# A change to a kernel

A Trainium2 kernel in Tile. Each change is traced through the code before it is run; then its result is given, and at the end why.

## The inputs

From the reference program:

~~~python
D_MODEL = 1024
BATCH = 1
SEQ = 1024
DEPTH = 1
GRID_W = 64
CTX_LEN = 256
NA_HEADS = 8
NA_HEAD_DIM = 64
NA_WIN_H = 8
NA_WIN_W = 16
RET_HEADS = 4
RET_QK_DIM = 128
RET_V_DIM = 256
RET_CHUNK = 128
D_FF = int(math.ceil(8 * D_MODEL / 3 / 128)) * 128
CONV_W = 3
ROPE_BASE = 10000.0
EPS = 1e-6
NA_W = NA_HEADS * NA_HEAD_DIM
RET_QK_W = RET_HEADS * RET_QK_DIM
RET_V_W = RET_HEADS * RET_V_DIM
IN_SPLITS = [NA_W, NA_W, NA_W, RET_QK_W, RET_QK_W, RET_V_W, RET_V_W, D_MODEL, D_MODEL]
IN_COLS = sum(IN_SPLITS)
IN_OFFSETS = [int(o) for o in np.cumsum(IN_SPLITS)[:-1]]
kernel_name = "hybrid_natten_retention_convffn_dit"
_drawn_inputs = setup_inputs
def setup_inputs(seed: int = 0) -> dict:
    key = jax.random.key(seed)
    ks = jax.random.split(key, 20)
    def nrm(k, shape, s):
        return jax.random.normal(k, shape, jnp.float32) * s
    base_decay = jnp.asarray(np.log(1.0 - 2.0 ** (-5.0 - np.arange(RET_HEADS))), jnp.float32)
    return {
        "x": nrm(ks[0], (BATCH, SEQ, D_MODEL), 1.0),
        "c": nrm(ks[1], (BATCH, D_MODEL), 1.0),
        "ctx": nrm(ks[2], (BATCH, CTX_LEN, D_MODEL), 1.0),
        "c_ctx": nrm(ks[3], (D_MODEL,), 1.0),
        "w_ada": nrm(ks[4], (DEPTH, D_MODEL, 6 * D_MODEL), 0.5 * D_MODEL ** -0.5),
        "b_ada": nrm(ks[5], (DEPTH, 6 * D_MODEL), 0.01),
        "norm1_g": 1.0 + nrm(ks[6], (DEPTH, D_MODEL), 0.01),
        "w_in": nrm(ks[7], (DEPTH, D_MODEL, IN_COLS), D_MODEL ** -0.5),
        "na_rpb": nrm(ks[8], (DEPTH, NA_HEADS, 2 * NA_WIN_H - 1, 2 * NA_WIN_W - 1), 0.1),
        "ret_log_decay_fwd": base_decay[None] * (1.0 + nrm(ks[9], (DEPTH, RET_HEADS), 0.05)),
        "ret_log_decay_bwd": base_decay[None] * (1.0 + nrm(ks[10], (DEPTH, RET_HEADS), 0.05)),
        "w_proj_na": nrm(ks[11], (DEPTH, NA_W, D_MODEL), NA_W ** -0.5),
        "w_proj_ret": nrm(ks[12], (DEPTH, RET_V_W, D_MODEL), RET_V_W ** -0.5),
        "w_out": nrm(ks[13], (DEPTH, D_MODEL, D_MODEL), D_MODEL ** -0.5),
        "norm2_g": 1.0 + nrm(ks[14], (DEPTH, D_MODEL), 0.01),
        "w_up": nrm(ks[15], (DEPTH, D_MODEL, 2 * D_FF), D_MODEL ** -0.5),
        "conv_w": nrm(ks[16], (DEPTH, CONV_W, 2 * D_FF), CONV_W ** -0.5),
        "conv_b": nrm(ks[17], (DEPTH, 2 * D_FF), 0.01),
        "w_down": nrm(ks[18], (DEPTH, D_FF, D_MODEL), D_FF ** -0.5),
        "final_norm_g": 1.0 + nrm(ks[19], (D_MODEL,), 0.01),
    }
def setup_inputs(seed=0):
    import zlib
    import numpy as np
    out = dict(_drawn_inputs(seed))
    spreads = {}
    factors = {'b_ada': 5.403,
     'norm1_g': 8.0,
     'na_rpb': 8.0,
     'norm2_g': 8.0,
     'conv_b': 8.0,
     'final_norm_g': 5.673}
    for name, (base, spread) in spreads.items():
        noise = np.random.default_rng([zlib.crc32(name.encode()), seed]).standard_normal(out[name].shape)
        drawn = base * np.exp(spread * noise) if base else spread * noise
        out[name] = __import__('jax').numpy.asarray(drawn.astype(out[name].dtype))
    for name, factor in factors.items():
        out[name] = (out[name] * factor).astype(out[name].dtype)
    return out
~~~

## The kernel

This version passes the check below. Parts that the changes do not touch are left out, as marked.

~~~python
from contextlib import nullcontext
import concourse.bass as bass
import concourse.tile as tile
from concourse import mybir
from concourse._compat import with_exitstack
from concourse.masks import make_identity
F32 = mybir.dt.float32
F32R = mybir.dt.float32r
AF = mybir.ActivationFunctionType
ALU = mybir.AluOpType
AX = mybir.AxisListType
PSUM = bass.MemoryType.PSUM
DRAM = bass.MemoryType.DRAM
P = 128
D = 1024
KB = D // P
T = 1024
NTB = T // P
C = 256
NCB = C // P
GW = 64
GR = T // GW
NJ = 8
NA_HEADS = 8
HD = 64
NPAIR = NA_HEADS // 2
RH = 4
DV = 256
FF = 2816
NF = FF // P
# ... lines 31 to 35 left out
def tile_hybrid_layer(ctx, tc: tile.TileContext, io, dbg=None):
    nc = tc.nc
    vec, act, pool, pe, sync = nc.vector, nc.scalar, nc.gpsimd, nc.tensor, nc.sync
    def sb(name, side, bufs=1):
        return tc.alloc_tile_pool(name=name, bufs=bufs, side=side, reuse_waits="tile")
    def ps(name, side, bufs=1):
        return tc.alloc_tile_pool(name=name, bufs=bufs, side=side, space=PSUM, reuse_waits="tile")
    dram = tc.alloc_tile_pool(name="dram", bufs=1, space=DRAM)
    d_ona = dram.tile([GR, NJ, 8, NPAIR * P], F32, name="d_ona")
# ... lines 45 to 47 left out
    d_gate = dram.tile([2 * KB, 2, P, 512], F32, name="d_gate")
    d_pn = dram.tile([KB, 2, P, 512], F32, name="d_pn")
# ... lines 50 to 53 left out
    d_w = dram.tile([NF // 2, 4, P, 512], F32, name="d_w")
# ... lines 55 to 62 left out
    ident = cpool.tile([P, P], F32, name="ident")
# ... lines 64 to 67 left out
    wpool = sb("wstream", "left")
    def split(hi, lo, src, lo_eng=None):
        act.copy(hi, src)
        (lo_eng or vec).tensor_tensor(lo, src, hi.bitcast(F32), ALU.subtract)
    def rawload(src, pin=lambda ins: ins):
        raw = wpool.tile([P, 512], F32, tag="raw", bufs=3, name="raw")
        pin(sync.dma_start(raw, src))
        return raw
    def wtile():
        return wpool.tile([P, 2, 512], F32R, tag="wc", bufs=6, name="wc")
    def wload(src, lo_eng=None, into=None):
        raw = rawload(src)
        wc = into if into is not None else wtile()
        split(wc[:, 0], wc[:, 1], raw, lo_eng)
        return wc
# ... lines 83 to 94 left out
    def mm_a(out, wcs, hi, lo):
        for _ in chain(out, wcs, hi, lo):
            pass
# ... lines 98 to 103 left out
    hxpool = sb("hx", "left")
# ... lines 105 to 121 left out
    def s_tile(tag, bufs, n=D):
# ... lines 123 to 134 left out
    def low(grid, half, kb, dt):
        p, n = (hxpool, 512) if grid else (hcpool, C)
        return p.tile([P, n], dt, tag=f"low{half}{kb}", name="low")
    for kb in (*range(KB // 2, KB), *range(KB // 2)):
        for half in range(2):
            hx[0][kb, half] = hxpool.tile([P, 512], F32R, tag=f"high{half}{kb}", name="hx0")
            xT[True, kb, half] = low(True, half, kb, F32)
    for kb in range(KB):
        xT[False, kb, 0] = low(False, 0, kb, F32)
    def p_tile(tag):
        return p0.tile([P, 512], F32, tag=tag, bufs=2 if tag == "tp" else 3, name=tag)
# ... lines 146 to 149 left out
        grid, half, i = tb < NTB, tb // 4 % 2 if tb < NTB else 0, tb % 4 if tb < NTB else tb - NTB
        for n, kb in enumerate(kbs):
# ... lines 152 to 154 left out
    copy = {"act": act.copy, "vec": vec.tensor_copy}
# ... lines 156 to 162 left out
        return x if (grid, half, kb) in moved else tps[grid, half, kb][:, : x.shape[-1]]
# ... lines 164 to 167 left out
        act.activation(h, turned(grid, half, kb), AF.Identity, bias=sh, scale=a)
    def mod_v(grid, half, kb, v=None):
# ... lines 170 to 193 left out
            arow[g] = p_tile("tp")
# ... lines 195 to 201 left out
        acolT[g] = p_tile("tp")
# ... lines 203 to 210 left out
        for kb in (2 * g, 2 * g + 1):
# ... lines 212 to 257 left out
    def mm_tile():
        return pmm.tile([P, 512], F32, tag="mm", bufs=2, name="mm")
    gate_list = [(db, br) for db in range(KB) for br in range(2)]
    spilled = {}
# ... lines 262 to 266 left out
    def gate_fill(p, tag, bufs, g, wg):
        db, br = g
        for half in range(2):
            m = mm_tile()
            yield from chain(m, wg, hxs(0, half), hxs(1, half), STEP)
            t = p.tile([P, 512], F32, tag=tag, bufs=bufs, name="gs")
            act.copy(t, m)
            sync.dma_start(d_gate[db * 2 + br, half], t)
            if half:
                spilled[g] = True
            yield
# ... lines 278 to 280 left out
    NK = T + C
# ... lines 282 to 288 left out
    def place_lows():
        for i in range(2):
            kls.append([na.tile([P, NK], F32R, name=f"kL{i}{h}") for h in range(2)])
# ... lines 292 to 350 left out
    class Unit:
# ... lines 352 to 358 left out
        def scores(self):
            j, nl, nt, k0, pair = self.j, self.nl, self.nt, self.g0 * P, self.pair
# ... lines 361 to 364 left out
            self.Pm = Pm = [na.tile([P, 640], F32, tag="P", bufs=2, name="P") for _ in range(2)]
# ... lines 366 to 409 left out
        def output(self):
# ... lines 411 to 418 left out
            pr = self.pair.pr
# ... lines 420 to 425 left out
    late = tc.keep_in_program_order
    def ada_col2(i):
        w = ada2[i]
        late(vec.scalar_tensor_tensor(w, w, 1.0, cs2[0], ALU.mult, ALU.mult, accum_out=col[:, 16 + i : 17 + i]))
# ... lines 430 to 459 left out
    nraw, nxt = {}, {}
# ... lines 461 to 463 left out
        nxt[i] = place if i else wtile()
# ... lines 465 to 476 left out
    def ctx_mm(t):
        m = mt[0, t, 2] = mm_tile()
        mm_a(m[:, :C], first[t], hcs(0), hcs(1))
    ch = {}
    with tc.manual_schedule():
# ... lines 482 to 788 left out
        s0.release()
        na = sb("na", "right")
        for shape, dt, tag, bufs in (
# ... lines 792 to 794 left out
            ([P, NJ + NCB, 2, 2, HD], F32R, "V", 1),
# ... lines 796 to 799 left out
        ):
            na.tile(shape, dt, tag=tag, bufs=bufs, name=tag)
        place = na.tile([P, NJ + NCB, 2, 2, HD], F32R, tag="V", bufs=1, name="place").rearrange("p g h i d -> p (g h i d)")
        place = place[:, 0:1024].rearrange("p (i n) -> p i n", i=2)
        place_lows()
        pairs.append(Pair(0))
# ... lines 806 to 825 left out
        p0.release()
        pmm = ps("mm_ps", "left")
        pna = ps("na_ps", "right")
        pairs.append(Pair(1))
# ... lines 830 to 846 left out
        ev_lo(1, 2, 0)
        ev_hi(2, 2, 0)
    bcol, gcol = cst["b"], cst["g"]
    lg = cst["lg"]
    pairs[0].load_bias()
    gates = []
    def prefetch(pr, t):
        if pr < NPAIR:
            blocks[pr, t] = load_block(pr, t)
        elif len(fill) < NA_FILL:
            gates.append(gate_load())
    def filler():
        for pr in range(1, NPAIR):
            if pr > 1:
                pairs.append(Pair(pr))
            for t in range(3):
                for half in (0, 1, 2) if t else (0, 1) if pr > 1 else ():
                    yield from pairs[pr].proj({t: blocks[pr, t]}, t, half)
                prefetch(pr + 1, t)
        while gates:
            g = gates.pop(0)
            yield from gate_fill(na, "gs", 1, *g)
            prefetch(NPAIR, 0)
    pieces = filler()
    for t in (1, 2):
# ... lines 872 to 877 stand in the diff
        u1 = us[i - 1] if 1 <= i <= NPAIR * NJ else None
        u2 = us[i - 2] if i >= 2 else None
        if i == 0:
# ... lines 881 to 886 stand in the diff
            u1.transp(0)
        piece()
        if u1:
            u1.transp(1)
        if live:
            pair = pairs[i // NJ]
            if i % NJ == 0 and i:
                pair.load_bias()
            us.append(Unit(pair, i % NJ))
            us[i].scores()
        if u2:
# ... lines 898 to 910 stand in the diff
    cosT = rc.tile([P, NTB + 1, 2, 32], F32, name="rope")
    sync.dma_start(cosT, io["rope"])
    Dm = rc.tile([P, RH, P], F32, name="Dm")
    def decay_masks():
        dtab = rt.tile([P, 4, P], F32, tag="dtab", bufs=1, name="dtab")
        sync.dma_start(dtab, io["dtab"])
        for h in range(RH):
            f, b = lg[:, 0, h : h + 1], lg[:, 1, h : h + 1]
            e1 = rt.tile([P, P], F32, tag="A0", bufs=1, name="e1")
            act.activation(e1, dtab[:, 0], AF.Exp, scale=f)
            act.activation(Dm[:, h], dtab[:, 1], AF.Exp, scale=b)
            vec.scalar_tensor_tensor(e1, e1, RKS, dtab[:, 2], ALU.mult, ALU.mult)
            vec.scalar_tensor_tensor(Dm[:, h], Dm[:, h], RKS, dtab[:, 3], ALU.mult, ALU.mult)
            vec.tensor_tensor(Dm[:, h], Dm[:, h], e1, ALU.add)
    class Head:
        def __init__(self, h):
            self.h = h
            fwd = h % 2 == 0
            self.order = list(range(NTB)) if fwd else list(range(NTB - 1, -1, -1))
            self.back = self.order[::-1]
            self.ci = 0 if fwd else 1
            self.oi = 1 - self.ci
            self.wr = []
            for kb in range(KB):
                t = rt.tile([P, 2, 512], F32R, tag="wx", bufs=2, name="wx") if kb >= 6 else None
                self.wr.append(wload(io["w_ret"][h, kb], into=t))
            self.init = [rt.tile([P, DV], F32, tag=f"init{i}", bufs=2, name=f"init{i}") for i in range(2)]
# ... lines 938 to 943 left out
        def front(self, i):
            src, tb = (hcp, i) if i < NCB else (hxp, self.order[i - NCB])
            c0 = P if i < NCB else 0
            m = mm_tile()
            for kb in range(KB):
# ... lines 949 to 951 left out
                if kb in (2, 5):
                    yield
            vtag = f"c{i}" if i < NCB else tb
            self.v[i] = v = rt.tile([P, 2, DV], F32R, tag=f"v{vtag}", bufs=1, name="v")
            act.copy(v[:, 0], m[:, 256:512])
            vec.tensor_tensor(v[:, 1], m[:, 256:512], v[:, 0].bitcast(F32), ALU.subtract)
            r0 = rt.tile([P, 2, 2, 2, 32], F32, tag="r0", bufs=2, name="r0")
            self.r0[i] = r0f = r0.rearrange("p q a t i -> p q (a t i)")
            if i < NCB:
                act.copy(r0f[:, 1], m[:, P : 2 * P])
                return
            r1 = rt.tile([P, 2, 2, 2, 32], F32, tag="r1", bufs=2, name="r1")
            mv = m[:, 0:256].rearrange("p (q a t i) -> p q a t i", q=2, a=2, t=2)
            for a, ti in ((0, tb), (1, NTB)):
# ... lines 966 to 971 left out
        def turn(self, i):
            if i < NCB:
                return
            tb = self.order[i - NCB]
            tp = prt.tile([P, 2, P], F32, tag="s", bufs=2, name="tp")
            for q in range(2):
                pe.transpose(tp[:, q], self.r0[i][:, q], ident)
            self.qk[tb] = qkt = rt.tile([P, 2, 2, P], F32R, tag=f"qk{tb}", bufs=1, name="qk")
            act.copy(qkt[:, 0], tp)
            vec.tensor_tensor(qkt[:, 1], tp, qkt[:, 0].bitcast(F32), ALU.subtract)
        def state(self, i):
            k, v = self.r0[i][:, 1], self.v[i]
            kz = rt.tile([P, 2, 2, P], F32R, tag="kz", bufs=2, name="kz")
            dS = prt.tile([P, 2, DV], F32, tag="w", bufs=2, name="dS")
            need = {NCB: (self.ci,), NCB + NTB - 1: (self.oi,)}.get(i, (0, 1))
            for d in need:
                act.activation(kz[:, d, 0], k, AF.Copy, scale=self.dec(d))
                vec.scalar_tensor_tensor(kz[:, d, 1], k, self.dec(d), kz[:, d, 0].bitcast(F32), ALU.mult, ALU.subtract)
            for d in need:
                mm3(dS[:, d], kz[:, d, 0], kz[:, d, 1], v[:, 0], v[:, 1], True, True)
# ... lines 992 to 1000 left out
            n = i - NCB
            tb = self.order[n]
            if n + 1 < NTB:
                nx = self.order[n + 1]
                s = rt.tile([P, DV], F32, tag=f"st{nx}", bufs=1, name="st")
                vec.scalar_tensor_tensor(s, self.sts[tb], self.dec(4 + self.ci), dS[:, self.ci], ALU.mult, ALU.add)
                self.sts[nx] = s
            if n > 0:
                d = rt.tile([P, DV], F32, tag=f"ds{tb}", bufs=1, name="ds")
                act.copy(d, dS[:, self.oi])
                self.dss[tb] = d
        def mix_a(self, n):
# ... lines 1013 to 1015 left out
            SS = rt.tile([P, 2, 2, DV], F32R, tag="SS", bufs=1, name="SS")
            for i, s in ((self.ci, self.sts[tb]), (self.oi, run)):
                act.copy(SS[:, 0, i], s)
                pool.tensor_tensor(SS[:, 1, i], s, SS[:, 0, i].bitcast(F32), ALU.subtract)
            if n + 1 < NTB:
                self.run = rt.tile([P, DV], F32, tag="run", bufs=2, name="run")
# ... lines 1022 to 1024 left out
            A0 = rt.tile([P, P], F32, tag="A0", bufs=1, name="A0")
            self.A[n] = A = rt.tile([P, 2, P], F32R, tag="Ahl", bufs=2, name="A")
            vec.tensor_tensor(A0, Ap, Dm[:, self.h], ALU.mult)
            split(A[:, 0], A[:, 1], A0)
# ... lines 1029 to 1031 left out
            self.o[n] = o = rt.tile([P, DV], F32, tag="o", bufs=3, name="o")
            act.activation(o, Q[:, 0], AF.Copy, scale=self.dec(2))
            vec.scalar_tensor_tensor(o, Q[:, 1], self.dec(3), o, ALU.mult, ALU.add)
        def mix_b(self, n):
            A, v, o = self.A[n], self.v[self.order.index(self.back[n]) + NCB], self.o[n]
# ... lines 1037 to 1039 left out
            bs = rt.tile([P, 6], F32, tag="bs", bufs=2, name="bs")
            mvr = rt.tile([P, 4], F32, tag="mvr", bufs=2, name="mvr")
# ... lines 1042 to 1045 left out
            vec.tensor_scalar(o, o, mvr[:, 0:1], mvr[:, 3:4], ALU.subtract, ALU.mult)
        def mix_c(self, n):
            tb, o = self.back[n], self.o[n]
            tp = prt.tile([P, 2, P], F32, tag="s", bufs=2, name="tpo")
            for b in range(2):
                pe.transpose(tp[:, b], o[:, b * P : (b + 1) * P], ident)
            h = self.h
            end = h == RH - 1 and n >= NTB - 2
            if end:
                ot = wpool.tile([P, 512], F32, tag="raw", bufs=3, name="oe")[:, : 2 * P].rearrange("p (b t) -> p b t", b=2)
            else:
                ot = rt.tile([P, 2, P], F32, tag="ot", bufs=2, name="ot")
            act.copy(ot, tp)
            stores.append((d_oret[2 * h : 2 * h + 2, :, tb * P : (tb + 1) * P].rearrange("b p t -> p b t"), ot))
            if not end:
                sync.dma_start(*stores.pop())
    stores = []
    class Mix:
        def __init__(self, head):
            self.head, self.n = head, 0
        def a(self):
            if self.n < NTB:
                self.head.mix_a(self.n)
        def b(self):
            if 0 <= self.n - 1 < NTB:
                self.head.mix_b(self.n - 1)
        def c(self):
            if 0 <= self.n - 2 < NTB:
# ... lines 1074 to 1101 stand in the diff
        step()
        if mix:
            mix.a()
            mix.b()
        step()
        if head:
            head.turn(i)
        if mix:
            mix.c()
        step()
        for _ in main:
# ... lines 1113 to 1120 stand in the diff
    for h in range(RH):
        head = Head(h)
        for i in range(NCB + NTB):
            slot(head.front(i), mix, *last)
            if i == 0:
                mix = Mix(last[0]) if h else None
            last = (head, i)
# ... lines 1128 to 1136 stand in the diff
        for _ in range(n):
            next(it, None)
            yield
    slot(pieces_of(tl, 2), mix, *last)
# ... lines 1141 to 1149 stand in the diff
    hcpool.release()
    rr = sb("gate_raws", "right")
    tg = sb("hx_sums", "right")
    onap = sb("onap", "right")
    ap_ = sb("ada2", "right")
    pg = ps("gate_ps", "right")
    KH = KB // 2
    def g_ps(name):
        return pg.tile([P, 512], F32, tag="g", bufs=6, name=name)
# ... lines 1159 to 1166 stand in the diff
            kb, c0 = k + KH * i, half * 512
            b[i, half] = t = g_raw("b")
            late(pool.tensor_tensor(t, hxp(0, kb, c0, 512).bitcast(F32), hxp(1, kb, c0, 512).bitcast(F32), ALU.add))
        b11, b12, b21, b22 = b[0, 0], b[0, 1], b[1, 0], b[1, 1]
        for c, o, x, y in (("T1", b11, b12, b11), ("T3", b12, b22, b12), ("T2", b22, b22, b11), ("T4", b21, b21, b22)):
            late(vec.tensor_tensor(o, x, y, ALU.subtract))
        yield
        for c, src in (("T2", b22), ("T1", b11), ("T3", b12), ("T4", b21)):
# ... lines 1175 to 1193 stand in the diff
    def with_vec(ins):
        prev = next(i for i in reversed(nc.cur_bb.bb.instructions) if i.engine == mybir.EngineType.DVE)
        tc.add_manual_dep(ins.ins, prev.name, mybir.DependencyInfo(mybir.DependencyClass.Sync, mybir.DependencyReason.DATA))
    class Seven:
        loaded = False
        def load(self, pin=lambda ins: ins):
            self.loaded = True
            self.a21, self.a22, self.a11, self.a12 = [self.raw(self.src[b, i]) for b, i in ((1, 0), (1, 1), (0, 0), (0, 1))]
            self.s1, self.s2, self.s3, self.s4 = (self.raw(None) for _ in range(4))
            pin(pool.tensor_tensor(self.s1, self.a21, self.a22, ALU.add))
            pool.tensor_tensor(self.s2, self.s1, self.a11, ALU.subtract)
            pool.tensor_tensor(self.s3, self.a11, self.a21, ALU.subtract)
            pool.tensor_tensor(self.s4, self.a12, self.s2, ALU.subtract)
        def fetch(self, b, half):
            pass
        def prod(self, bank, a, c, first, last):
            w = wtile()
            split(w[:, 0], w[:, 1], a)
            for k, (xh, xl) in enumerate(self.moving(c)):
                open3(bank, w[:, 0, k * P : (k + 1) * P], w[:, 1, k * P : (k + 1) * P], xh, xl, first and k == 0, last and k == KH - 1)
        def add(self, b, half, bank, x):
            vec.tensor_tensor(self.dst(b, half), bank, x, ALU.add)
            self.done(b, half)
        def step(self, n):
            if n == 0:
                if not self.loaded:
                    self.load()
                self.banks()
                self.p1, self.u2, self.u3 = (self.tmp() for _ in range(3))
                self.prod(self.X, self.a11, "B11", True, False)
                act.copy(self.p1, self.X)
# ... lines 1225 to 1246 left out
    HALVES = {"B11": (0, 0), "B21": (KH, 0), "B22": (KH, 1)}
    def interleaved(n0, n):
        return [(i, k) for _, i, k in sorted((7 * i + 2 * k, i, k) for i in range(n0, n) for k in range(7))]
    class Gates(Seven):
        def __init__(self, kind, n):
            self.kind, self.n = kind, n
            w = io["w_rg" if kind == "ret" else "w_gate"]
            self.src = {(b, i): w[n, b, i] for b in range(2) for i in range(2)}
            self.c = {}
        def raw(self, src):
            t = g_raw("wr")
            if src is not None:
                sync.dma_start(t, src)
            return t
        def tmp(self):
            return gr.tile([P, 512], F32, tag="p", bufs=6, name="pu")
        def banks(self):
            self.X, self.Y, self.Z = (g_ps("u") for _ in range(3))
        def moving(self, c):
            if c[0] == "T":
                return [(hxT[c][0][:, k], hxT[c][1][:, k]) for k in range(KH)]
            k0, half = HALVES[c]
            return [(hxp(0, k0 + k, half * 512, 512), hxp(1, k0 + k, half * 512, 512)) for k in range(KH)]
        def dst(self, b, half):
            self.c[b, half] = gr.tile([P, 512], F32, tag="c", bufs=5, name="c")
            return self.c[b, half]
        def c11(self):
            self.done(0, 0, self.dst(0, 0), self.X)
        def fetch(self, b, half):
            if self.kind == "ret" or b == 0:
                self.o = gr.tile([P, 512], F32, tag="o", bufs=2, name="o")
                sync.dma_start(self.o, d_oret[2 * self.n + b, :, half * 512 : half * 512 + 512] if self.kind == "ret" else d_pn[self.n, half])
        def done(self, b, half, t=None, src=None):
            t = self.c[b, half]
            src, n, cs = t if src is None else src, self.n, slice(half * 512, half * 512 + 512)
            act.activation(t, src, AF.Silu if self.kind == "ret" else AF.Sigmoid)
            if self.kind == "ret" or b == 0:
                vec.tensor_tensor(t, t, self.o, ALU.mult)
# ... lines 1285 to 1310 stand in the diff
    a2 = cpool.tile([P, KB], F32, name="a2")
    pool.tensor_scalar(a2, col[:, 32:40], 1.0, None, ALU.add)
    pool.tensor_tensor(a2, a2, gcol[:, 1], ALU.mult)
    tpa = g_ps("tpa")
    pe.transpose(tpa[:32, :P], col[:, 16:48], ident)
    arow = ap_.tile([32, P], F32, name="arow")
    act.copy(arow, tpa[:32, :P])
# ... lines 1318 to 1344 stand in the diff
    gpool = [sb(f"gates{i}", "right") for i in range(2)]
    def gtile(half, dt, name):
        return gpool[half].tile([P, 512], dt, tag="g", bufs=2 * KB + 1, name=name)
    sg = {}
    def merge_load(db, halves=(0, 1)):
        for half in halves:
            sg[db, 0, half] = gtile(half, F32, "sg")
            sync.dma_start(sg[db, 0, half], d_pn[db, half])
            sg[db, 1, half] = t = gtile(half, F32, "sg")
            sync.dma_start(t, d_gate[2 * db + 1, half])
# ... lines 1355 to 1393 stand in the diff
        wo[kb, 0] = wload(io["w_out"][0, kb], into=t)
    hxpool.release()
    pg.release()
    pmm.release()
# ... lines 1398 to 1403 stand in the diff
        t = (wop if kb >= 6 else op).tile([P, 2, 512], F32R, tag="wx", bufs=2, name="wx") if kb >= 4 else None
        wo[kb, 1] = wload(io["w_out"][1, kb], into=t)
    def out_proj(tb):
        half, ts = tb // 4, slice((tb % 4) * P, (tb % 4 + 1) * P)
        x1 = op.tile([P, D], F32, tag="x1", bufs=3, name="x1")
        xr = op.tile([P, D], F32, tag="xn", bufs=2, name="xn")
        sync.dma_start(x1, io["x"][tb * P : (tb + 1) * P])
        for dh in range(2):
            cs = slice(dh * 512, dh * 512 + 512)
            m = po.tile([P, 512], F32, tag="o", bufs=2, name="om")
            for kb in range(KB):
                wc = wo[kb, dh]
                h_, l_ = mg[kb, half]
                mm3(m, h_[:, ts], l_[:, ts], wc[:, 0], wc[:, 1], kb == 0, kb == KB - 1)
            vec.tensor_tensor(xr[:, cs], m, gate1[:, cs], ALU.mult)
            vec.tensor_tensor(x1[:, cs], xr[:, cs], x1[:, cs], ALU.add)
        sync.dma_start(d_x1[tb * P : (tb + 1) * P], x1)
        ss = op.tile([P, 2], F32, tag="ss", bufs=2, name="ss")
        act.activation(xr, x1, AF.Square, accum_out=ss[:, 0:1])
        vec.tensor_scalar(ss[:, 0:1], ss[:, 0:1], 1.0 / D, EPS, ALU.mult, ALU.add)
        pool.tensor_tensor(ss[:, 1:2], ss[:, 0:1], mhalf[:, 0:1], ALU.pow)
        vec.tensor_scalar(xr, x1, ss[:, 1:2], None, ALU.mult)
        return xr
    def norm_out(tb, xr):
        half, ts = tb // 4, slice((tb % 4) * P, (tb % 4 + 1) * P)
        if tb == 4:
            h2[1] = [(gtile(0, F32R, "h2h"), gtile(0, F32R, "h2l")) for _ in range(KB)]
# ... lines 1431 to 1434 left out
        for kg in range(2):
            tp = po.tile([P, 4, P], F32, tag="t", bufs=2, name="tp2")
            for k in range(4):
                pe.transpose(tp[:, k], xr[:, (kg * 4 + k) * P : (kg * 4 + k + 1) * P], ident)
            for k in range(4):
                kb = kg * 4 + k
                t = h2[half][kb]
                h_, l_ = (t[:, 0, ts], t[:, 1, ts]) if half == 0 else (t[0][:, ts], t[1][:, ts])
                a, sh = a2[:, kb : kb + 1], col[:, 24 + kb : 25 + kb]
                act.activation(h_, tp[:, k], AF.Identity, bias=sh, scale=a)
                v = vr[:, kb]
                vec.tensor_scalar(v, tp[:, k], a, sh, ALU.mult, ALU.add)
                vec.tensor_tensor(l_, v, h_.bitcast(F32), ALU.subtract)
# ... lines 1448 to 1451 left out
        vec.tensor_tensor(b11, b12, b11, ALU.subtract)
        vec.tensor_tensor(b12, b22, b12, ALU.subtract)
        vec.tensor_tensor(b22, b22, b11, ALU.subtract)
        vec.tensor_tensor(b21, b21, b22, ALU.subtract)
        for c, t in enumerate((b11, b22, b12, b21)):
            sync.dma_start(d_t[c, tb - 4], t)
    xr = None
    for tb in range(NTB):
        nx = out_proj(tb)
        if tb:
            norm_out(tb - 1, xr)
        xr = nx
    def up(u, wu, half):
        h = h2[half]
        hi, lo = ([t[:, i] for t in h] if half == 0 else [t[i] for t in h] for i in range(2))
        mm_a(u[:, half * 512 : half * 512 + 512], wu, lambda k: hi[k], lambda k: lo[k])
    def up_load(j, br):
        return [wload(io["w_up"][j, br, i]) for i in range(2)]
    def u_tile(n):
        return pu[n // 2 % 2].tile([P, T], F32, tag="u", bufs=2, name="u")
    early = []
    for br in range(2):
        early.append((u_tile(br), up_load(0, br)))
        up(*early[br], 0)
    norm_out(NTB - 1, xr)
    po.release()
    pu.append(ps("u_ps1", "left"))
    op.release()
    wop.release()
    gpool[1].release()
    rp = sb("raws", "right")
    tpl = sb("combs", "right")
    tap = sb("conv", "right")
    cw = tap.tile([P, 2 * NF, 3], F32, name="cw")
    sync.dma_start(cw, io["conv_w"])
    cb = tap.tile([P, 2 * NF], F32, name="cb")
    sync.dma_start(cb, io["conv_b"])
# ... lines 1489 to 1505 left out
    def conv(j, gate, value):
        at = tap.tile([P, T], F32, tag="act", bufs=3, name="at")
        ta = tap.tile([P, T], F32, tag="ta", bufs=1, name="ta")
        for br, u, dst in ((0, gate, ta), (1, value, at)):
            blk = br * NF + j
            act.activation(dst, u, AF.Identity, bias=cb[:, blk : blk + 1], scale=cw[:, blk, 1:2])
            vec.scalar_tensor_tensor(dst[:, 1:T], u[:, 0 : T - 1], cw[:, blk, 0:1], dst[:, 1:T], ALU.mult, ALU.add)
            vec.scalar_tensor_tensor(dst[:, 0 : T - 1], u[:, 1:T], cw[:, blk, 2:3], dst[:, 0 : T - 1], ALU.mult, ALU.add)
# ... lines 1514 to 1516 left out
        if j < NH:
            sync.dma_start(d_a[A11, j], acts[j][0])
            return
        j -= NH
        (a11, a21), (a12, a22) = acts[j], acts[j + NH]
# ... lines 1522 to 1524 left out
        for c, x, y, o in ((S1, a21, a22, ALU.add), (S2, S1, a11, ALU.subtract), (S3, a11, a21, ALU.subtract), (S4, a12, S2, ALU.subtract)):
            x, y = (prev[v] if isinstance(v, int) else v for v in (x, y))
            prev[c] = wpool.tile([P, 512], F32, tag="raw", bufs=3, name="sa")
            pool.tensor_tensor(prev[c], x, y, o)
            sync.dma_start(d_a[c, j], prev[c])
    def u_out():
        return tap.tile([P, T], F32, tag="uu", bufs=4, name="uu")
    def comb(c):
        t = [tpl.tile([P, 4, KH, P], F32R, name=f"T{c}{i}") for i in range(2)]
        for b in range(4):
            if b % 2 == 0:
                pair = u_out()
            raw = pair[:, b % 2 * 512 : b % 2 * 512 + 512]
            sync.dma_start(raw, d_t[c, b])
            split(t[0][:, b], t[1][:, b], raw.rearrange("p (k t) -> p k t", k=KH))
        return t
    combs = {}
    class Up(Seven):
        def __init__(self, n, j):
            self.n, self.j = n, j
            self.src = {(b, i): io["w_up"][j, b, i] for b in range(2) for i in range(2)}
        def raw(self, src):
            return ur_load(src) if src is not None else rp.tile([P, 512], F32, tag="r", bufs=12, name="s")
        def tmp(self):
            return gtile(0, F32, "pu")
        def banks(self):
# ... lines 1551 to 1553 left out
            self.u = [u_out() for _ in range(2)]
        def moving(self, c):
            if c[0] == "T":
                h_, l_ = combs[c]
                return [(h_[:, :, k], l_[:, :, k]) for k in range(KH)]
            k0, half = HALVES[c]
            return [(t[:, 0], t[:, 1]) if half == 0 else t for t in h2[half][k0 : k0 + KH]]
        def dst(self, b, half):
            return self.u[b][:, half * 512 : half * 512 + 512]
        def c11(self):
            act.copy(self.dst(0, 0), self.X)
# ... lines 1565 to 1568 left out
    def down_source(j, c):
        x, n = c[0], int(c[1:])
        if x == "T":
            return d_w[j, n - 1]
        if x == "B":
            return io["w_down"][n % 10 - 1, NH * (n // 10 - 1) + j]
        return d_a[{"A11": A11, "A12": A12, "A22": A22, "S1": S1, "S2": S2, "S3": S3, "S4": S4}[c], j]
    seq = [j + NH * i for j in range(NH) for i in range(2)]
    PLAIN = 2
    units = [Up(n, j) for n, j in enumerate(seq)]
    units[PLAIN].load(with_vec)
    for n, j in enumerate(seq[:PLAIN]):
        us2 = []
        for br in range(2):
# ... lines 1583 to 1585 left out
            us2.append(u)
        for c in ((1, 0), (2, 3))[n]:
            combs[f"T{c + 1}"] = comb(c)
        conv(j, *us2)
    units[PLAIN + 1].load()
    for i, n in interleaved(PLAIN, NF):
        units[i].step(n)
    pu[1].release()
    pu[0].release()
    tap.release()
    tpl.release()
    dp = sb("down", "right")
    pd = [ps(f"d_ps{i}", ("right", "left")[i]) for i in range(2)]
    fg = dp.tile([P, D], F32, name="fg")
    sync.dma_start(fg, io["final_g"].to_broadcast([P, D]))
    gate2 = brow(3, dp.tile([P, D], F32, name="gate2"))
    ssf = dp.tile([P, NTB, 5], F32, name="ssf")
    QB = NTB // 2
    NL = 4
    def dw_tile(tag, bufs):
        return dp.tile([P, 512], F32, tag=tag, bufs=bufs, name=tag)
    def operands(p, j):
        a, w = h2p.tile([P, 2, 512], F32R, tag="h2", bufs=KB, name="ahl"), wtile()
        for t, c in zip((a, w), DOWN[p]):
            split(t[:, 0], t[:, 1], stream.get((j, c)))
# ... lines 1611 to 1615 left out
    def gs(dh):
        return slice(dh * 512, dh * 512 + 512)
    banks = [[pd[g].tile([P, 512], F32, tag="y", bufs=4, name="y") for _ in range(QB)] for g in range(2)]
    def steps(p, js, first, last):
        g = p % 2
        for j in js:
            a, w = operands(p, j)
            for b in range(QB):
                ts = slice(b * P, (b + 1) * P)
                open3(banks[g][b], a[:, 0, ts], a[:, 1, ts], w[:, 0], w[:, 1], first and j == 0, last and j == NH - 1)
# ... lines 1626 to 1628 left out
    def early_part(tb, dh):
        s, z = ssf[:, tb], part[tb, dh]
        pool.tensor_scalar(s[:, 2:3], s[:, dh : dh + 1], 1.0 / D, EPS, ALU.mult, ALU.add)
        pool.tensor_tensor(z, z, fg[:, gs(dh)], ALU.mult)
    def finish(tb, dh):
        s, ts = ssf[:, tb], slice(tb * P, (tb + 1) * P)
        pool.tensor_scalar(s[:, 3:4], s[:, dh : dh + 1], 1.0 / D, s[:, 2:3], ALU.mult, ALU.add)
# ... lines 1636 to 1639 left out
        sync.dma_start(io["out"][ts, gs(1 - dh)], z0)
        sync.dma_start(io["out"][ts, gs(dh)], z1)
    stream = Stream([(j, c) for p in DOWN for j in range(NH) for c in p], 8)
    p1, u2, u3 = ([gtile(0, F32, "pd") for _ in range(QB)] for _ in range(3))
    steps(0, range(NH), True, False)
    for b in range(QB):
        act.copy(p1[b], banks[0][b])
    steps(1, range(NH), True, False)
    for b in range(QB):
        vec.tensor_tensor(u2[b], banks[1][b], p1[b], ALU.add)
    steps(2, range(NH), False, True)
    for b in range(QB):
        x, z = rows_of(b, 0), dw_tile("x2", NTB)
# ... lines 1653 to 1657 left out
    steps(3, range(NH), False, False)
# ... lines 1659 to 1663 left out
    steps(4, range(NH), True, False)
    for b in range(QB):
        x, z = rows_of(QB + b, 1), dw_tile("x2", NTB)
# ... lines 1667 to 1672 left out
    steps(5, range(NH), False, True)
# ... lines 1674 to 1682 left out
    steps(6, range(NH - NL), False, False)
    tl = [operands(6, j) for j in range(NH - NL, NH)]
    with tc.manual_schedule():
        for b in range(QB):
            ts = slice(b * P, (b + 1) * P)
            for i, (a, w) in enumerate(tl):
                open3(banks[0][b], a[:, 0, ts], a[:, 1, ts], w[:, 0], w[:, 1], False, i == NL - 1)
# ... lines 1690 to 1697 left out
    pd[1].release()
    pd[0].release()
    dp.release()
    rp.release()
    gpool[0].release()
    h2p.release()
    wpool.release()
    edge.release()
    cpool.release()
    dram.release()
def layout(inputs):
# ... lines 1709 to 1712 left out
    cols = lambda v: v.reshape(-1, P).T
# ... lines 1714 to 1720 left out
    out["w_ada1"] = ac(w_ada[:, :2048].T.reshape(2, KB, P, D).transpose(1, 0, 2, 3)[2 * NPE :])
    out["w_ada2"] = ac(w_ada[:, 2048:].T.reshape(32, P, D))
# ... lines 1723 to 1729 left out
    out["w_qkv"] = ac(np.stack([np.stack([stat(blk(o + p * P)) for o in (0, o_k, o_v)]) for p in range(NPAIR)]))
    out["w_ret"] = ac(
        np.stack(
            [
                np.concatenate([blk(o_rq + h * P), blk(o_rk + h * P), w_in[:, o_rv + h * DV : o_rv + (h + 1) * DV]], 1).reshape(KB, P, 512)
                for h in range(RH)
# ... lines 1736 to 1738 left out
    out["w_rg"] = ac(np.stack([np.stack([stat(blk(o_rg + h * DV + b * P)) for b in range(2)]) for h in range(RH)]))
    out["w_gate"] = ac(np.stack([np.stack([stat(blk(o + d * P)) for o in (o_ga, o_gb)]) for d in range(KB)]))
    pn, prt = g["w_proj_na"][0], g["w_proj_ret"][0]
    out["w_pna"] = ac(np.stack([stat(pn[:, d * P : (d + 1) * P]) for d in range(KB)]))
    out["w_pret"] = ac(np.stack([stat(prt[:, d * P : (d + 1) * P]) for d in range(KB)]))
    out["w_out"] = ac(g["w_out"][0].reshape(KB, P, 2, 512).transpose(2, 0, 1, 3))
    wu = g["w_up"][0]
    out["w_up"] = ac(np.stack([np.stack([stat(wu[:, b * FF + j * P : b * FF + (j + 1) * P]) for b in range(2)]) for j in range(NF)]))
    out["w_down"] = ac(g["w_down"][0].reshape(NF, P, 2, 512).transpose(2, 0, 1, 3))
    out["conv_w"] = ac(g["conv_w"][0].reshape(3, 2 * NF, P).transpose(2, 1, 0))
    out["conv_b"] = ac(g["conv_b"][0].reshape(2 * NF, P).T)
# ... lines 1750 to 1755 left out
    for j, gs in ((0, (0, 1)), (1, (0, 1, 2)), (NJ - 1, (NJ - 2, NJ - 1))):
        qc = j * 8 + np.arange(8)
        c0 = np.clip(qc - 8, 0, GW - 16)
        for gk in gs:
# ... lines 1760 to 1766 left out
            idx.append(i.reshape(P, P))
    out["na_bias"] = ac(flat[:, np.concatenate(idx, 1)])
    lgs = np.stack([g["ret_log_decay_fwd"][0], g["ret_log_decay_bwd"][0]])
    out["lg"] = ac(np.broadcast_to(lgs[None], (P, 2, RH)))
# ... lines 1771 to 1775 left out
    tok = np.arange(T).reshape(NTB, P)
# ... lines 1777 to 1780 left out
def build(nc, arrays):
    io = {k: nc.dram_tensor(f"in_{k}", a.shape, mybir.dt.from_np(a.dtype), kind="ExternalInput").ap() for k, a in arrays.items()}
    io["out"] = nc.dram_tensor("out_0_dram", (T, D), F32, kind="ExternalOutput").ap()
    with tile.TileContext(nc) as tc:
        tile_hybrid_layer(tc, io)
def kernel(**inputs):
    import concourse.bacc as _bacc
    from concourse.bass_utils import run_bass_kernel_spmd as _run
# ... lines 1789 to 1792 left out
    return r.results[0]["out_0_dram"].reshape(1, T, D)
~~~

## The check

Each version is built for the chip and then run in the instruction-level simulator with its race detector on. The run must end, and the outputs must be finite and agree with the reference within bounds. A version can fail by a data race, a semaphore race, a deadlock, NaN or inf, wrong values, a read of memory that it has not written, or a refusal by the build. The simulator fills memory that was never written with NaN and refuses most reads of bytes that still belong to an earlier tile. Tile gives a tile its slot at its first write; tiles of one tag take their slots in the order in which the code first writes them, while other ready work may be reordered; a deadlock over slots is found when the kernel is built.

## Change 1, to the kernel above

~~~diff
--- before.py
+++ after.py
@@ -872,6 +872,34 @@
         prefetch(1, t)
     def piece():
         next(pieces, None)
+    NH = NF // 2
+    def down_sums():
+        def load(j, n):
+            t = na.tile([P, 512], F32, tag="pj", bufs=3, name="pj")
+            sync.dma_start(t, io["w_down"][n % 2, NH * (n // 2) + j])
+            return t
+        def minus(o, x, y):
+            late(pool.tensor_tensor(o, x, y, ALU.subtract))
+        store = None
+        for j in range(NH):
+            b0, b1 = load(j, 0), load(j, 1)
+            yield
+            b3 = load(j, 3)
+            minus(b0, b1, b0)
+            yield
+            sync.dma_start(d_w[j, 0], b0)
+            minus(b1, b3, b1)
+            yield
+            sync.dma_start(d_w[j, 2], b1)
+            minus(b3, b3, b0)
+            yield
+            sync.dma_start(d_w[j, 1], b3)
+            b2 = load(j, 2)
+            yield
+            minus(b2, b2, b3)
+            yield
+            sync.dma_start(d_w[j, 3], b2)
+    sums = down_sums()
     us = []
     for i in range(NPAIR * NJ + 2):
         live = i < NPAIR * NJ
@@ -881,6 +909,7 @@
             ada_load()
         for n in (0, 1) if i == 1 else (i,) if 1 < i < 32 else ():
             ada_col2(n)
+        next(sums, None)
         if u1:
             if u1.j == 0:
                 u1.pair.values()
@@ -898,13 +927,24 @@
             u2.output()
         if u1:
             u1.values()
+        next(sums, None)
         piece()
         piece()
-    for _ in pieces:
-        pass
+    for it in (pieces, sums):
+        for _ in it:
+            pass
     pna.release()
     na.release()
     csp.release()
+    onl = sb("ona0", "left")
+    d_onat = d_ona.rearrange("r j c d -> (r j c) d")
+    ona = [[onl.tile([P, NPAIR, 512], F32R, name=f"ona0{w}") for w in range(2)], None]
+    def ona_turn(n, raw, tp):
+        for k in range(NPAIR):
+            pe.transpose(tp[:, k], raw[:, k * P : (k + 1) * P], ident)
+        dst = [t[:, :, n % 4 * P : (n % 4 + 1) * P] for t in ona[n // 4]]
+        act.copy(dst[0], tp)
+        vec.tensor_tensor(dst[1], tp, dst[0].bitcast(F32), ALU.subtract)
     rc = sb("retc", "right")
     rt = sb("ret", "right")
     prt = ps("ret_ps", "right")
@@ -1074,28 +1114,6 @@
                 self.head.mix_c(self.n - 2)
         def done(self):
             return self.n >= NTB + 2
-    NH = NF // 2
-    def down_sums(pool_, j0, j1, bufs=8):
-        def load(j, n):
-            t = pool_.tile([P, 512], F32, tag="pj", bufs=bufs, name="pj")
-            sync.dma_start(t, io["w_down"][n % 2, NH * (n // 2) + j])
-            return t
-        ts, store = [load(j0, n) for n in range(4)], None
-        yield
-        for j in range(j0, j1):
-            nxt = []
-            for n, (c, x, y, o) in enumerate(((1, 1, 0, 0), (3, 3, 1, 1), (2, 3, 0, 3), (4, 2, 3, 2))):
-                late(pool.tensor_tensor(ts[o], ts[x], ts[y], ALU.subtract))
-                if store:
-                    sync.dma_start(*store)
-                store = (d_w[j, c - 1], ts[o])
-                if j + 1 < j1:
-                    nxt.append(load(j + 1, n))
-                yield
-            ts = nxt
-        sync.dma_start(*store)
-    RET_SUMS, GATE_SUMS = 5, 9
-    ret_sums = down_sums(rt, 0, RET_SUMS)
     def slot(main, mix, head=None, i=None):
         def step():
             next(main, None)
@@ -1113,8 +1131,6 @@
             pass
         if head:
             head.state(i)
-            if i < NCB + NTB - 3 and (head.h == 0 or i >= NCB):
-                next(ret_sums, None)
         if mix:
             mix.n += 1
     mix, last = None, (None, None)
@@ -1128,9 +1144,14 @@
             if h == 0 and i == NCB:
                 decay_masks()
     def tail():
+        n = 0
         for _ in range(RET_FILL):
             g = gate_load()
-            yield from gate_fill(rt, "kz", 2, *g)
+            for _ in gate_fill(rt, "kz", 2, *g):
+                yield
+                if n % 4 == 1 and n // 4 < 4:
+                    ona_turn(n // 4, rawload(d_onat[n // 4 * P : (n // 4 + 1) * P]), mm_tile().rearrange("p (k t) -> p k t", k=NPAIR))
+                n += 1
     STEP = 2
     tl = tail()
     def pieces_of(it, n):
@@ -1141,9 +1162,8 @@
     mix = Mix(head)
     while not mix.done():
         slot(pieces_of(tl, 2 if mix.n < NTB else 3), mix)
-    for it in (tl, ret_sums):
-        for _ in it:
-            pass
+    for _ in tl:
+        pass
     prt.release()
     rt.release()
     rc.release()
@@ -1159,8 +1179,7 @@
     def g_raw(name):
         return rr.tile([P, 512], F32, tag="r", bufs=10, name=name)
     hxT = {c: [tg.tile([P, KH, 512], F32R, name=f"hx{c}{i}") for i in range(2)] for c in ("T2", "T1", "T3", "T4")}
-    ona = [onap.tile([P, NPAIR, T], F32R, name=f"ona{i}") for i in range(2)]
-    d_onat = d_ona.rearrange("r j c d -> (r j c) d")
+    ona[1] = [onap.tile([P, NPAIR, 512], F32R, name=f"ona1{w}") for w in range(2)]
     def hx_sums(k):
         b = {}
         for i, half in ((0, 1), (0, 0), (1, 1), (1, 0)):
@@ -1175,19 +1194,12 @@
             split(hxT[c][0][:, k], hxT[c][1][:, k], src)
         yield
     onr = []
-    for n in range(KB):
+    for n in range(4, NTB):
         raw = g_raw("onr")
         sync.dma_start(raw, d_onat[n * P : (n + 1) * P])
         onr.append(raw)
     while stores:
         sync.dma_start(*stores.pop(0))
-    for n, raw in enumerate(onr):
-        tp = pg.tile([P, NPAIR, P], F32, tag="g", bufs=6, name="tpn")
-        for k in range(NPAIR):
-            pe.transpose(tp[:, k], raw[:, k * P : (k + 1) * P], ident)
-        dst = [ona[w][:, :, n * P : (n + 1) * P] for w in range(2)]
-        act.copy(dst[0], tp)
-        vec.tensor_tensor(dst[1], tp, dst[0].bitcast(F32), ALU.subtract)
     def open3(out, ah, al, bh, bl, first, last):
         for n, (a, b) in enumerate(((ah, bh), (ah, bl), (al, bh))):
             pe.matmul(out, a, b, start=first and n == 0, stop=last and n == 2, skip_group_check=True)
@@ -1285,26 +1297,28 @@
             sync.dma_start(d_orr[2 * n + b, :, cs] if self.kind == "ret" else d_pn[n, half] if b == 0 else d_gate[2 * n + 1, half], t)
     nsp = len(spilled) // 2
     gu = [Gates("ret", h) for h in range(RH)] + [Gates("merge", db) for db in range(nsp, KB)]
-    hs = None
-    for db in range(KB):
-        if db % 2 == 0:
-            hs = hx_sums(db // 2)
+    hs, wp = None, {}
+    for n, (db, half) in enumerate(((0, 0), (1, 0), (0, 1), (1, 1), *((db, half) for db in range(2, KB) for half in range(2)))):
+        if n % 4 == 0:
+            hs = hx_sums(n // 4)
             next(hs)
-        wp = [wload(io["w_pna"][db, 0])]
-        for half in range(2):
-            sl_ = slice(half * 512, half * 512 + 512)
-            m = g_ps("pn")
-            mm_a(m, wp, lambda k: ona[0][:, k, sl_], lambda k: ona[1][:, k, sl_])
-            t = onap.tile([P, 512], F32, tag="pn", bufs=3, name="pnt")
-            if (db, 0) in spilled:
-                g = onap.tile([P, 512], F32, tag="sg", bufs=2, name="sgt")
-                sync.dma_start(g, d_gate[2 * db, half])
-                act.activation(g, g, AF.Sigmoid)
-                vec.tensor_tensor(t, m, g, ALU.mult)
-            else:
-                act.copy(t, m)
-            sync.dma_start(d_pn[db, half], t)
-        if db % 2 == 0:
+        if db not in wp:
+            wp[db] = [wload(io["w_pna"][db, 0])]
+        m = g_ps("pn")
+        mm_a(m, wp[db], lambda k: ona[half][0][:, k], lambda k: ona[half][1][:, k])
+        if n == 0:
+            for i, raw in enumerate(onr):
+                ona_turn(4 + i, raw, pg.tile([P, NPAIR, P], F32, tag="g", bufs=6, name="tpn"))
+        t = onap.tile([P, 512], F32, tag="pn", bufs=3, name="pnt")
+        if (db, 0) in spilled:
+            g = onap.tile([P, 512], F32, tag="sg", bufs=2, name="sgt")
+            sync.dma_start(g, d_gate[2 * db, half])
+            act.activation(g, g, AF.Sigmoid)
+            vec.tensor_tensor(t, m, g, ALU.mult)
+        else:
+            act.copy(t, m)
+        sync.dma_start(d_pn[db, half], t)
+        if n % 4 == 2:
             next(hs)
     gu[0].load()
     pool.tensor_tensor(col[:, 16:48], col[:, 16:48], bcol[:, 16:48], ALU.add)
@@ -1318,27 +1332,31 @@
     sync.dma_start(d_ada, arow)
     ap_.release()
     onap.release()
+    onl.release()
     gr = sb("gates", "right")
+    orl = sb("orr", "left")
     orr = {}
+    PLACES = {(0, 0): (1, 0), (1, 0): (0, 0), (1, 1): (0, KH)}
     def orr_raw(half, k):
-        i, kb = (k // KH if half else 1 - k // KH), k % KH + KH * half
-        orr[half, k] = [hxpool.tile([P, 512], F32R, tag=f"{t}{i}{kb}", bufs=1, name="orr") for t in ("high", "low")]
+        if (half, k // KH) in PLACES:
+            i, k0 = PLACES[half, k // KH]
+            orr[half, k] = [hxpool.tile([P, 512], F32R, tag=f"{t}{i}{k0 + k % KH}", bufs=1, name="orr") for t in ("high", "low")]
+        else:
+            orr[half, k] = [orl.tile([P, 512], F32R, name=f"orr{t}{k}") for t in range(2)]
         return orr[half, k], rawload(d_orr[k, :, half * 512 : half * 512 + 512], late)
-    gate_sums = down_sums(gr, RET_SUMS, GATE_SUMS)
     steps = interleaved(0, len(gu))
-    n0, fetched = steps.index((len(gu) - 1, 0)), None
+    n0, fetched = steps.index((len(gu) - 1, 0)) - 6, None
+    fetches = [(0, k) for k in range(2 * RH)] + [(1, k) for k in range(KH)]
+    wp_next = []
     for n, (i, k) in enumerate(steps):
         gu[i].step(k)
-        if n % 3 == 1:
-            next(gate_sums, None)
         if fetched:
             split(*fetched[0], fetched[1])
             fetched = None
-        if n0 <= n < n0 + 2 * RH:
-            fetched = orr_raw(0, n - n0)
-    wp0 = [wload(io["w_pret"][0, i]) for i in range(2)]
-    for _ in gate_sums:
-        pass
+        if 0 <= n - n0 < len(fetches):
+            fetched = orr_raw(*fetches[n - n0])
+        if n >= len(steps) - 3 and len(wp_next) < 2:
+            wp_next.append(wload(io["w_pret"][0, len(wp_next)]))
     gr.release()
     tg.release()
     rr.release()
@@ -1355,39 +1373,30 @@
             if (db, 1) in spilled:
                 act.activation(t, t, AF.Sigmoid)
     wop = sb("wout", "right")
-    gate1 = wop.tile([P, D], F32, name="gate1")
     def brow(i, t):
         sync.dma_start(t, d_ada[8 * i : 8 * i + 8].rearrange("a b -> (a b)").unsqueeze(0).to_broadcast([P, D]))
         return t
-    pjp = sb("out_sums", "right")
-    out_sums = down_sums(pjp, GATE_SUMS, NH, 7)
     mg = {}
-    wp_next = wp0
-    for db in range(KB):
-        wp = wp_next
-        if db == 0:
-            merge_load(0, (0,))
-            for k in range(2 * RH):
-                hl, raw = orr_raw(1, k)
-                split(*hl, raw)
-            merge_load(0, (1,))
-        if db + 1 < KB:
-            wp_next = [wload(io["w_pret"][db + 1, i]) for i in range(2)]
-            merge_load(db + 1)
-        if db == 2:
-            brow(0, gate1)
-        for half in range(2):
-            m = g_ps("pr")
-            mm_a(m, wp, lambda k: orr[half, k][0], lambda k: orr[half, k][1])
-            g = sg[db, 1, half]
-            vec.tensor_tensor(g, m, g, ALU.mult)
-            (vec if db == KB - 1 else pool).tensor_tensor(g, g, sg[db, 0, half], ALU.add)
-            h_, l_ = gtile(half, F32R, "mh"), gtile(half, F32R, "ml")
-            split(h_, l_, g)
-            mg[db, half] = (h_, l_)
-            if db > 1:
-                next(out_sums, None)
-    pjp.release()
+    wps = {0: wp_next}
+    merge_load(0, (0,))
+    for k in range(KH, 2 * RH):
+        hl, raw = orr_raw(1, k)
+        split(*hl, raw)
+    merge_load(0, (1,))
+    for n, (db, half) in enumerate(((0, 0), (1, 0), (0, 1), (1, 1), *((db, half) for db in range(2, KB) for half in range(2)))):
+        nx = 1 if n == 0 else db + 1
+        if nx < KB and nx not in wps:
+            wps[nx] = [wload(io["w_pret"][nx, i]) for i in range(2)]
+            merge_load(nx)
+        m = g_ps("pr")
+        mm_a(m, wps[db], lambda k: orr[half, k][0], lambda k: orr[half, k][1])
+        g = sg[db, 1, half]
+        vec.tensor_tensor(g, m, g, ALU.mult)
+        (vec if db == KB - 1 else pool).tensor_tensor(g, g, sg[db, 0, half], ALU.add)
+        h_, l_ = gtile(half, F32R, "mh"), gtile(half, F32R, "ml")
+        split(h_, l_, g)
+        mg[db, half] = (h_, l_)
+    orl.release()
     wo = {}
     for kb in range(KB):
         t = wop.tile([P, 2, 512], F32R, tag="wo", bufs=KB, name="wo")
@@ -1398,6 +1407,7 @@
     h2p = sb("h2", "left")
     h2 = [[h2p.tile([P, 2, 512], F32R, tag="h2", bufs=KB, name="h2a") for _ in range(KB)], None]
     op = sb("outp", "right")
+    gate1 = brow(0, op.tile([P, D], F32, name="gate1"))
     po = ps("out_ps", "left")
     pu = [ps("u_ps0", "right")]
     for kb in (6, 7, 0, 1, 2, 3, 4, 5):
~~~

### Trace

1. Hunks in order.
   - NA phase: `down_sums` moves here, into pool `na`, tag `pj` bufs=3. `next(sums, None)` runs twice per trip, and a drain follows.
   - After `csp.release()`: left pool `onl` holds `ona[0]` (two [P,4,512] tiles), and `ona_turn` is defined.
   - Retention: the old `down_sums` in `rt` goes. `tail` adds four `ona_turn` calls on a `raw` tile and a `mm` bank.
   - Gate phase: `ona[1]` is in `onap`, `onr` has 4 tiles, and the projection order is (0,0),(1,0),(0,1),(1,1),(2,0)...
   - Gates: `gate_sums` goes. `orl` (left) and `PLACES` hold `orr`, fetches start six steps earlier, and `wp_next` loads at the end.
   - Merge: new order, dict `wps`, no `pjp`. `gate1` moves to `op`.

2. `down_sums` values. The old table gave t0=t1-t0 to d_w 0, t1=t3-t1 to d_w 2, t3=t3-t0 to d_w 1, t2=t2-t3 to d_w 3. The new `minus(b0, b1, b0)`, `minus(b1, b3, b1)`, `minus(b3, b3, b0)`, `minus(b2, b2, b3)` store to 0, 2, 1, 3. All four agree.

3. Do three slots lock? j=0: b0, b1, b3 fill slots 0, 1, 2. b2 is the fourth tile and needs one of them gone; b0's last readers are its store and `minus(b3, b3, b0)`, both emitted before `b2 = load(j, 2)`. At j=1, b0 can take b1's slot (its store is already emitted), and b1 can take b3's, whose last readers are the store to d_w 1 and `minus(b2, b2, b3)`, emitted before. The store of b2 is emitted before those loads and needs only an earlier subtraction. No wait points forward. Stores that read a tile and the load that overwrites it are related through the tile's release.

4. Trips: 5 yields × 11 = 55, against 34 × 2 = 68 calls, so all end inside the loop; the drain also precedes `na.release()`. `NH` and `late` are bound before use. The Pool operands are SBUF fp32. Does another `na` tile use tag `pj`? The lines of `Pair` are left out. The `na` total grows by 3 × 2048 = 6144 bytes; its total cannot be formed.

5. Space elsewhere. `onl` is 2 × 4 × 512 × 4 = 16384 bytes; `rt` loses `pj` 8 × 2048 = 16384. In the gate phase, 32768 of `ona` becomes 16384 + 16384. In the gates, `gr` loses 16384 and `orl` takes 4 × 2 × 2048 = 16384. In the merge, `pjp` (14336) and `gate1` (4096) go while `orl` stays 16384. `gate1` leaves `wop` for `op`, both live together. Every phase is even or smaller.

6. Pool order. `onl` is left; its release comes after `onap.release()`, `orl` opens after it, and `orl.release()` precedes `hxpool.release()`. `hcpool.release()` now happens while `onl` is open. If `hcpool` were on the left under `onl`, the stack order would break. Its line is left out; its release between `rc.release()` and `rr` (right) suits the right side. Open, not a finding.

7. `tail`. n=1, 5, 9, 13 give `ona_turn(0..3)`. If the fill had under 14 resumptions, `ona[0]` would keep unwritten columns. `RET_FILL` and `chain` are left out, but the slots ask for about 2 + 8×2 + 2×3 = 24 pieces of this fill, so 14 are expected.

8. PSUM in `tail`. `mm_tile()` has bufs=2: the open accumulation `m` holds one bank and the transposes take the other. The Trainium skill's PSUM page limits `first_mm` clearing to one 2 KiB bank, so `m` keeps its bits. The next `m` waits for either evacuation, both emitted earlier. `front` no longer runs here.

9. `raw` in `tail`. Two `oe` tiles are held from mix.n=8 until `stores` is popped, leaving one slot. The fourth turn falls near the seventh slot, before that. Later weight raws need no held tile. `d_ona` rows 0..511 were stored in the NA phase, and the read goes through the same DRAM tile.

10. Projection. At n=0, `hx_sums(0)` makes 4 raws beside 4 `onr`: 8 of 10. `m` holds one `g` bank and four `tpn` rotate through the rest; each is read by the copies in `ona_turn`. `ona[1]` is first read at n=2, after those writes. `hs` is created at n=0, 4, 8, 12 and resumed at 2, 6, 10, 14: k=0..3, two nexts each, matching two yields. `ona[half][0][:, k]` is [P,512] for k 0..3.

11. Steps order by 7i+2k. With last unit L, n0' = index of (L,0), and ten steps run from there. Fetches occupy n0'-6..n0'+5: (0,0..3), (0,4..7), (1,0..3); the last split is at n0'+6. All 12 finish.

12. Does `orr` overwrite live `hx`? (0,0..3) goes to half 1, kb 0..3; `HALVES` has only B11, B21, B22, so nobody reads it after `hx_sums`. (0,4..7) goes to `orl`. (1,0..3) goes to half 0, kb 0..3 (B11), whose last read is (L,0) at n0', before the fetch at n0'+2. (1,4..7) goes to kb 4..7 (B21), after the loop. B22 is untouched. Each tile's writer is traced behind the last reader.

13. Is `d_orr` written first? The ret units end at key 7·3+12 = 33. k=6 is fetched at key 7L, so L≥5 is enough, meaning nsp≤6 of 8. `NA_FILL` is left out; nsp=7 would need 14 of 16 branches spilled, which the roughly 24 pieces of the tail make unlikely.

14. Merge weights. n=0 loads db 1 and n=1 loads db 2: with db 0 that is 6 `wc` tiles, exactly bufs=6. n=4 loads db 3 after (0,1) at n=2 finished db 0, and n=6 loads db 4 after (1,1). No forward wait.

15. `gtile`, 17 per half. At db=6: 12 in `mg`, `sg` of 6 and 7 are 4. After the add `sg[6,0]` is free: 12+1+2+2 = 17. It fits. At (0,1), half 1 holds six `sg`, far below 17.

16. Merge operands. `orr[half,k]` exists for all 16 pairs: 8 + 4 in the loop and 4 from `range(KH, 2 * RH)`. `wps[0]` gets both tiles at the last steps, two held beside the `prod` tile. `gate1` is loaded before `out_proj`, from `d_ada`, written earlier.

17. Weighing: no printed line yields a fault. The riskiest new access is the earlier overwrite of `hx` tiles by `orr`, closed by `PLACES` with `HALVES`. Residual risks are the side of `hcpool`, the 6 KiB in `na`, and the hidden fill counts. The forecast is a pass.

Verdict before the run: it passes the check (chance of passing: 80 in 100).

### Result

The version passed the check.

## Why change 1 passed

A near version deadlocked:

~~~text
DeadlockException: Deadlock detected!
Tile orr_10028 (needed by I-10052, InstTensorTensor from kernel.py::71) is waiting for a slot of tag 'orr' (without tag= or offset=, a tile's tag is its name) of pool 'orr' (bufs=1); all of that tag's slots are held by orr_10027.
Tile raw_10126 (needed by I-10127, InstDMACopy from kernel.py::74) is waiting for a slot of tag 'raw' (without tag= or offset=, a tile's tag is its name) of pool 'wstream' (bufs=3); all of that tag's slots are held by raw_10029, raw_10055, raw_10099.
If the tiles on a line above must be live at the same time, raise bufs= for their tag or give some of them another tag.
  line 1803, in kernel: build(nc, arrays)
[cut]
~~~

From that version to this one:

~~~diff
--- before.py
+++ after.py
@@ -1343,5 +1343,5 @@
             orr[half, k] = [hxpool.tile([P, 512], F32R, tag=f"{t}{i}{k0 + k % KH}", bufs=1, name="orr") for t in ("high", "low")]
         else:
-            orr[half, k] = [orl.tile([P, 512], F32R, name="orr") for _ in range(2)]
+            orr[half, k] = [orl.tile([P, 512], F32R, name=f"orr{t}{k}") for t in range(2)]
         return orr[half, k], rawload(d_orr[k, :, half * 512 : half * 512 + 512], late)
     steps = interleaved(0, len(gu))
@@ -1374,5 +1374,4 @@
                 act.activation(t, t, AF.Sigmoid)
     wop = sb("wout", "right")
-    gate1 = wop.tile([P, D], F32, name="gate1")
     def brow(i, t):
         sync.dma_start(t, d_ada[8 * i : 8 * i + 8].rearrange("a b -> (a b)").unsqueeze(0).to_broadcast([P, D]))
@@ -1390,6 +1389,4 @@
             wps[nx] = [wload(io["w_pret"][nx, i]) for i in range(2)]
             merge_load(nx)
-        if n == 4:
-            brow(0, gate1)
         m = g_ps("pr")
         mm_a(m, wps[db], lambda k: orr[half, k][0], lambda k: orr[half, k][1])
@@ -1411,4 +1408,5 @@
     h2 = [[h2p.tile([P, 2, 512], F32R, tag="h2", bufs=KB, name="h2a") for _ in range(KB)], None]
     op = sb("outp", "right")
+    gate1 = brow(0, op.tile([P, D], F32, name="gate1"))
     po = ps("out_ps", "left")
     pu = [ps("u_ps0", "right")]
~~~

The place most easily broken is the new pool `orl`. In `orr_raw`, keys (0,4..7) miss `PLACES`, so their high and low tiles come from `orl`, opened with bufs=1. All eight must live together until the merge matmuls of half 0 read them.

The line that keeps this right is `orl.tile([P, 512], F32R, name=f"orr{t}{k}") for t in range(2)`. The message states the rule: without tag= or offset=, a tile's tag is its name. Eight names give eight one-slot tags, 8 × 2048 = 16384 bytes per partition.

The near version wrote `name="orr"` for all of them. `split` first writes the high tile, orr_10027, which takes the only slot. Its low tile, orr_10028, is the output of I-10052, the subtraction in `split`. It can never get a slot, because orr_10027 is also an input of that subtraction and is read later by the merge. The raw tile feeding the split, likely raw_10029, then stays held. The other two `raw` slots jam as well, and raw_10126 waits in turn.

The `hxpool` branch was safe in both versions, since its tag `f"{t}{i}{k0 + k % KH}"` already differs per tile.

On a chip. No chip run of this version is shown, and a pass in the simulator leaves that open.

The trace in hindsight. The forecast was right. Steps 5 and 12 carried it for the new pool, but only by counting `orl` as "4 × 2 × 2048"; neither tested that the eight names give eight tags, the one point where the near version died. Step 4 is false: "5 yields × 11 = 55". Each trip of `down_sums` has 6 yields, so 66, still under the 68 calls. Steps 7 and 13 guessed at the left-out `RET_FILL` and `NA_FILL`, and step 12's last reader of B11 rests partly on left-out lines of `Seven.step`. The pass settles the open doubts on the side of `hcpool`, the 6144 bytes added to `na`, and the fill counts for this build.

To carry over. When a change moves tiles that must live together into a bufs=1 pool without tag=, check that each has its own name, because the name is then the tag; a byte count that assumes separate slots does not show it.
